# Feed-forward phase of the hybrid block: reordering the gate/up and down projections over hidden groups, with the transposed operands that go through the deferred queue

A Trainium2 kernel in Tile, reviewed for correctness before it was run.

## The reference

~~~python
import jax, jax.numpy as jnp
from jax import lax
import numpy as np
D_MODEL = 2048
BATCH = 1
SEQ = 256
DEPTH = 1
N_HEADS_A = D_MODEL // 256
HEAD_DIM_A = 128
WIDTH_A = N_HEADS_A * HEAD_DIM_A
MOBA_BLOCK = 256
MOBA_TOPK = 3
Q_CHUNK = 128
SGU_WIDTH = D_MODEL // 2
SGU_GROUPS = 8
SGU_GROUP_DIM = SGU_WIDTH // SGU_GROUPS
SGU_CHUNK = 128
N_MEM = 256
N_HEADS_M = 4
HEAD_DIM_M = D_MODEL // 8
WIDTH_M = N_HEADS_M * HEAD_DIM_M
D_FF = -(-8 * D_MODEL // (3 * 256)) * 256
N_BRANCH = 3
W_IN_COLS = 3 * WIDTH_A + 2 * SGU_WIDTH + WIDTH_M + N_BRANCH * D_MODEL
SPLITS = [WIDTH_A, 2 * WIDTH_A, 3 * WIDTH_A, 3 * WIDTH_A + SGU_WIDTH,
          3 * WIDTH_A + 2 * SGU_WIDTH, 3 * WIDTH_A + 2 * SGU_WIDTH + WIDTH_M]
NEG_INF = -1e30
EPS = 1e-6
kernel_name = 'hybrid_moba_gmlp_memxattn_block'
def rmsnorm(x, g):
    xf = x.astype(jnp.float32)
    y = xf * lax.rsqrt(jnp.mean(xf * xf, axis=-1, keepdims=True) + EPS)
    return (y * g.astype(jnp.float32)).astype(x.dtype)
def alibi_slopes(n_heads):
    return 2.0 ** (-8.0 * jnp.arange(1, n_heads + 1, dtype=jnp.float32) / n_heads)
def moba_attention(q, k, v):
    B, H, S, dh = q.shape
    nb = -(-S // MOBA_BLOCK)
    pad = nb * MOBA_BLOCK - S
    kb = jnp.pad(k, ((0, 0), (0, 0), (0, pad), (0, 0))).reshape(B, H, nb, MOBA_BLOCK, dh)
    vb = jnp.pad(v, ((0, 0), (0, 0), (0, pad), (0, 0))).reshape(B, H, nb, MOBA_BLOCK, dh)
    slopes = alibi_slopes(H)
    q = q * dh ** -0.5
    kmean = jnp.mean(kb.astype(jnp.float32), axis=3)
    gate = jnp.einsum('bhtd,bhnd->bhtn', q.astype(jnp.float32), kmean)
    q_block = jnp.arange(S) // MOBA_BLOCK
    past = jnp.arange(nb)[None, :] < q_block[:, None]
    gate = jnp.where(past, gate, NEG_INF)
    n_sel = min(MOBA_TOPK, nb)
    _, sel = lax.top_k(gate, n_sel)
    nq = S // Q_CHUNK
    qc = jnp.moveaxis(q.reshape(B, H, nq, Q_CHUNK, dh), 2, 0)
    selc = jnp.moveaxis(sel.reshape(B, H, nq, Q_CHUNK, n_sel), 2, 0)
    bi = jnp.arange(B)[:, None, None, None]
    hi = jnp.arange(H)[None, :, None, None]
    def one_chunk(args):
        qi, si, c = args
        t = c * Q_CHUNK + jnp.arange(Q_CHUNK)
        own = (c * Q_CHUNK) // MOBA_BLOCK
        k_sel = kb[bi, hi, si]
        v_sel = vb[bi, hi, si]
        s_pos = si[..., None] * MOBA_BLOCK + jnp.arange(MOBA_BLOCK)
        sc_sel = jnp.einsum('bhqd,bhqnkd->bhqnk', qi, k_sel).astype(jnp.float32)
        dist_sel = (t[None, None, :, None, None] - s_pos).astype(jnp.float32)
        sc_sel = sc_sel - slopes[None, :, None, None, None] * dist_sel
        valid = jnp.arange(n_sel) < own
        sc_sel = jnp.where(valid[:, None], sc_sel, NEG_INF)
        k_own = lax.dynamic_index_in_dim(kb, own, axis=2, keepdims=False)
        v_own = lax.dynamic_index_in_dim(vb, own, axis=2, keepdims=False)
        o_pos = own * MOBA_BLOCK + jnp.arange(MOBA_BLOCK)
        dist_own = (t[:, None] - o_pos[None, :]).astype(jnp.float32)
        sc_own = jnp.einsum('bhqd,bhkd->bhqk', qi, k_own).astype(jnp.float32)
        sc_own = jnp.where(dist_own >= 0, sc_own - slopes[None, :, None, None] * dist_own, NEG_INF)
        sc = jnp.concatenate([sc_sel.reshape(B, H, Q_CHUNK, n_sel * MOBA_BLOCK), sc_own], axis=-1)
        p = jax.nn.softmax(sc, axis=-1).astype(v.dtype)
        p_sel = p[..., :n_sel * MOBA_BLOCK].reshape(B, H, Q_CHUNK, n_sel, MOBA_BLOCK)
        p_own = p[..., n_sel * MOBA_BLOCK:]
        return (jnp.einsum('bhqnk,bhqnkd->bhqd', p_sel, v_sel)
                + jnp.einsum('bhqk,bhkd->bhqd', p_own, v_own))
    out = lax.map(one_chunk, (qc, selc, jnp.arange(nq)))
    return jnp.moveaxis(out, 0, 2).reshape(B, H, S, dh)
def spatial_gating(u, v, g, w_s, b_s):
    B, S, _ = u.shape
    u = jax.nn.gelu(u)
    v = rmsnorm(jax.nn.gelu(v), g)
    nc = S // SGU_CHUNK
    vc = v.reshape(B, nc, SGU_CHUNK, SGU_GROUPS, SGU_GROUP_DIM)
    w = w_s * jnp.tril(jnp.ones((SGU_CHUNK, SGU_CHUNK), dtype=w_s.dtype))
    mixed = jnp.einsum('gts,bnsgc->bntgc', w, vc) + b_s.T[None, None, :, :, None]
    return u * mixed.reshape(B, S, SGU_WIDTH)
def memory_attention(qm, km, vm):
    sc = jnp.einsum('bshd,bmhd->bhsm', qm, km).astype(jnp.float32) * HEAD_DIM_M ** -0.5
    p = jax.nn.softmax(sc, axis=-1).astype(vm.dtype)
    return jnp.einsum('bhsm,bmhd->bshd', p, vm)
def setup_inputs(seed: int = 0) -> dict:
    key = jax.random.key(seed)
    ks = jax.random.split(key, 20)
    f32 = jnp.float32
    def nrm(k, shape, fan_in):
        return jax.random.normal(k, shape, f32) * fan_in ** -0.5
    def gain(k, shape):
        return 1.0 + 0.01 * jax.random.normal(k, shape, f32)
    return {
        'x': jax.random.normal(ks[0], (BATCH, SEQ, D_MODEL), f32),
        'mem': jax.random.normal(ks[1], (BATCH, N_MEM, D_MODEL), f32),
        'g_mix': gain(ks[2], (DEPTH, D_MODEL)),
        'w_in': nrm(ks[3], (DEPTH, D_MODEL, W_IN_COLS), D_MODEL),
        'gq_a': gain(ks[4], (DEPTH, HEAD_DIM_A)),
        'gk_a': gain(ks[5], (DEPTH, HEAD_DIM_A)),
        'g_sgu': gain(ks[6], (DEPTH, SGU_WIDTH)),
        'w_sgu': nrm(ks[7], (DEPTH, SGU_GROUPS, SGU_CHUNK, SGU_CHUNK), SGU_CHUNK),
        'b_sgu': gain(ks[8], (DEPTH, SGU_GROUPS, SGU_CHUNK)),
        'gq_m': gain(ks[9], (DEPTH, HEAD_DIM_M)),
        'gk_m': gain(ks[10], (DEPTH, HEAD_DIM_M)),
        'g_mem': gain(ks[11], (DEPTH, D_MODEL)),
        'w_mem_kv': nrm(ks[12], (DEPTH, D_MODEL, 2 * WIDTH_M), D_MODEL),
        'w_branch': nrm(ks[13], (DEPTH, N_BRANCH, WIDTH_A, D_MODEL), WIDTH_A),
        'w_out': nrm(ks[14], (DEPTH, D_MODEL, D_MODEL), D_MODEL),
        'g_ffn': gain(ks[15], (DEPTH, D_MODEL)),
        'w_gate_up': nrm(ks[16], (DEPTH, D_MODEL, 2 * D_FF), D_MODEL),
        'w_down': nrm(ks[17], (DEPTH, D_FF, D_MODEL), D_FF),
    }
def reference(x, mem, g_mix, w_in, gq_a, gk_a, g_sgu, w_sgu, b_sgu, gq_m, gk_m, g_mem,
              w_mem_kv, w_branch, w_out, g_ffn, w_gate_up, w_down):
    B, S, _ = x.shape
    M = mem.shape[1]
    for l in range(DEPTH):
        h = rmsnorm(x, g_mix[l])
        z = h @ w_in[l]
        qa, ka, va, ub, vb, qm, gates = jnp.split(z, SPLITS, axis=-1)
        qa = rmsnorm(qa.reshape(B, S, N_HEADS_A, HEAD_DIM_A), gq_a[l]).transpose(0, 2, 1, 3)
        ka = rmsnorm(ka.reshape(B, S, N_HEADS_A, HEAD_DIM_A), gk_a[l]).transpose(0, 2, 1, 3)
        va = va.reshape(B, S, N_HEADS_A, HEAD_DIM_A).transpose(0, 2, 1, 3)
        ya = moba_attention(qa, ka, va).transpose(0, 2, 1, 3).reshape(B, S, WIDTH_A)
        yb = spatial_gating(ub, vb, g_sgu[l], w_sgu[l], b_sgu[l])
        kvm = rmsnorm(mem, g_mem[l]) @ w_mem_kv[l]
        km, vm = jnp.split(kvm, 2, axis=-1)
        km = rmsnorm(km.reshape(B, M, N_HEADS_M, HEAD_DIM_M), gk_m[l])
        vm = vm.reshape(B, M, N_HEADS_M, HEAD_DIM_M)
        qm = rmsnorm(qm.reshape(B, S, N_HEADS_M, HEAD_DIM_M), gq_m[l])
        ym = memory_attention(qm, km, vm).reshape(B, S, WIDTH_M)
        ga, gb, gm = jnp.split(jax.nn.sigmoid(gates), N_BRANCH, axis=-1)
        merged = (ga * (ya @ w_branch[l, 0]) + gb * (yb @ w_branch[l, 1])
                  + gm * (ym @ w_branch[l, 2]))
        x = x + merged @ w_out[l]
        hf = rmsnorm(x, g_ffn[l])
        gt, up = jnp.split(hf @ w_gate_up[l], 2, axis=-1)
        x = x + (jax.nn.silu(gt) * up) @ w_down[l]
    return x
_first_inputs = setup_inputs
def setup_inputs(seed=0):
    import zlib
    import numpy as np
    out = dict(_first_inputs(seed))
    spreads = {}
    factors = {'g_mix': 8.0,
     'gq_a': 8.0,
     'gk_a': 8.0,
     'g_sgu': 8.0,
     'b_sgu': 8.0,
     'gq_m': 8.0,
     'gk_m': 8.0,
     'g_mem': 8.0,
     'g_ffn': 8.0}
    for name, (base, spread) in spreads.items():
        noise = np.random.default_rng([zlib.crc32(name.encode()), seed]).standard_normal(out[name].shape)
        drawn = base * np.exp(spread * noise) if base else spread * noise
        out[name] = __import__('jax').numpy.asarray(drawn.astype(out[name].dtype))
    for name, factor in factors.items():
        out[name] = (out[name] * factor).astype(out[name].dtype)
    return out
_narrow_inputs = setup_inputs
def setup_inputs(seed=0):
    out = dict(_narrow_inputs(seed))
    wider = {'gq_a': 5.14,
     'gk_a': 4.36,
     'g_sgu': 8.7,
     'b_sgu': 6.76,
     'gq_m': 4.72,
     'gk_m': 4.47,
     'g_mem': 4.82,
     'g_ffn': 5.66}
    for name, times in wider.items():
        mean = out[name].mean()
        out[name] = (mean + times * (out[name] - mean)).astype(out[name].dtype)
    return out
_drawn_inputs = setup_inputs
def setup_inputs(seed=0):
    import zlib
    import numpy as np
    out = dict(_drawn_inputs(seed))
    spreads = {}
    factors = {}
    for name, (base, spread) in spreads.items():
        noise = np.random.default_rng([zlib.crc32(name.encode()), seed]).standard_normal(out[name].shape)
        drawn = base * np.exp(spread * noise) if base else spread * noise
        out[name] = __import__('jax').numpy.asarray(drawn.astype(out[name].dtype))
    for name, factor in factors.items():
        out[name] = (out[name] * factor).astype(out[name].dtype)
    return out
~~~

## The kernel before

This version read memory that it had not written, or went out of bounds:

~~~text
RuntimeError: Attempt to read data for sbuf tensor actT_11639 (id: 2025) accessed memory that's potentially conflicting with
  - actT_7783 (line 46, id: 1369)
~~~

~~~python
import math
from collections import deque
from contextlib import ExitStack
import concourse.bass as bass
import concourse.tile as tile
from concourse import mybir
from concourse._compat import with_exitstack
F32 = mybir.dt.float32
F32R = mybir.dt.float32r
U16 = mybir.dt.uint16
AF = mybir.ActivationFunctionType
ALU = mybir.AluOpType
AX = mybir.AxisListType
P = 128
S = 256
NT = S // P
D = 2048
KD = D // P
NC = 512
HA = 8
HM = 4
WA = 1024
DFF = 5632
NFF = DFF // NC
EPS = 1e-6
COL_Q, COL_K, COL_V, COL_U, COL_VB, COL_QM, COL_G = 0, 1024, 2048, 3072, 4096, 5120, 6144
NK = 2
GAIN_NAMES = ["g_mem", "g_mix", "g_ffn", "gq_a", "gk_a", "gq_m", "gk_m", "b_sgu"]
GAINS = {"mem": 0, "mix": 16, "ffn": 32, "qa": 48, "ka": 49, "qm": 50, "km": 52, "b": 54}
NGAIN = 62
@with_exitstack
def hybrid_block(ctx: ExitStack, tc: tile.TileContext, x, xT, memr, memT_in, gains, g_sgu, w_sguT, w_in, w_mem_kv,
                 w_branch, w_out, w_gate_up, w_down, out):
    nc = tc.nc
    cp = ctx.enter_context(tc.tile_pool(name="cp", bufs=1))
    big = ctx.enter_context(tc.tile_pool(name="big", bufs=14))
    wk = ctx.enter_context(tc.tile_pool(name="wk", bufs=12))
    wr = ctx.enter_context(tc.tile_pool(name="wr", bufs=6))
    wsp = ctx.enter_context(tc.tile_pool(name="wsp", bufs=4))
    st = ctx.enter_context(tc.tile_pool(name="st", bufs=8))
    tr = ctx.enter_context(tc.tile_pool(name="tr", bufs=2))
    ps_acc = ctx.enter_context(tc.tile_pool(name="ps_acc", bufs=4, space=bass.MemoryType.PSUM))
    ps_tp = ctx.enter_context(tc.tile_pool(name="ps_tp", bufs=2, space=bass.MemoryType.PSUM))
    ps_sm = ctx.enter_context(tc.tile_pool(name="ps_sm", bufs=2, space=bass.MemoryType.PSUM))
    def bigt(shape, dtype=F32, nm="big"):
        return big.tile(shape, dtype, tag="big", name=nm)
    def quad(nm):
        return bigt([P, 2, 4, S], F32R, nm)
    def wkt(nm="wk"):
        return wk.tile([P, NC], F32, tag="wk", name=nm)
    def stt(n, nm="st"):
        return st.tile([P, 16], F32, tag="st", name=nm)[:, :n]
    def acct():
        return ps_acc.tile([P, NC], F32, tag="acc", name="acc")
    def tpt():
        return ps_tp.tile([P, NC], F32, tag="tp", name="tp")
    def smt():
        return ps_sm.tile([P, NC], F32, tag="sm", name="sm")
    def rawt():
        return wr.tile([P, NK * NC], F32, tag="raw", name="raw")
    gT = cp.tile([P, NGAIN], F32, name="gT")
    nc.scalar.dma_start(gT, gains)
    ident = cp.tile([P, P], F32, name="ident")
    nc.gpsimd.memset(ident, 0.0)
    nc.gpsimd.affine_select(out=ident, in_=ident, compare_op=ALU.not_equal, fill=1.0, base=0,
                            pattern=[[-1, P]], channel_multiplier=1)
    mhalf = cp.tile([P, 16], F32, name="mhalf")
    nc.vector.memset(mhalf, -0.5)
    warm = cp.tile([P, 16], F32, name="warm")
    nc.scalar.activation(warm, mhalf, AF.Copy)
    for nm, n, s in (("qa", 1, 128.0 ** -0.5), ("qm", 2, 256.0 ** -0.5), ("b", 8, 0.5)):
        o = GAINS[nm]
        nc.vector.tensor_scalar_mul(gT[:, o:o + n], gT[:, o:o + n], s)
    dist = cp.tile([P, 3 * P], F32, name="dist")
    nc.gpsimd.iota(dist[:, 0:P], pattern=[[-1, P]], base=0, channel_multiplier=1,
                   allow_small_or_imprecise_dtypes=True)
    nc.gpsimd.iota(dist[:, P:3 * P], pattern=[[-1, 2 * P]], base=P, channel_multiplier=1,
                   allow_small_or_imprecise_dtypes=True)
    nc.gpsimd.affine_select(out=dist[:, 0:P], in_=dist[:, 0:P], compare_op=ALU.is_ge, fill=1e33, base=0,
                            pattern=[[-1, P]], channel_multiplier=1)
    nc.gpsimd.affine_select(out=dist[:, P:3 * P], in_=dist[:, P:3 * P], compare_op=ALU.is_ge, fill=1e33, base=P,
                            pattern=[[-1, 2 * P]], channel_multiplier=1)
    def gcol(nm, i=0):
        return gT[:, GAINS[nm] + i:GAINS[nm] + i + 1]
    def rpow(dst, src):
        nc.gpsimd.tensor_tensor(out=dst, in0=src, in1=mhalf[:, :src.shape[1]], op=ALU.pow)
    later, clock = deque(), [0]
    def defer(f, units=1):
        later.append((clock[0] + units, f))
    def tick():
        clock[0] += 1
        if later and later[0][0] < clock[0]:
            later.popleft()[1]()
    def flush():
        while later:
            later.popleft()[1]()
    def split_evac(hi, lo, src, scale):
        if isinstance(scale, float):
            nc.scalar.activation(hi, src, AF.Copy, scale=scale)
        else:
            nc.scalar.activation(hi, src, AF.Identity, scale=scale)
        nc.vector.scalar_tensor_tensor(lo, src, scale, hi.bitcast(F32), op0=ALU.mult, op1=ALU.subtract)
    def split_w(raw, hi, lo):
        nc.scalar.activation(hi, raw, AF.Copy)
        nc.vector.tensor_tensor(out=lo, in0=raw, in1=hi.bitcast(F32), op=ALU.subtract)
    def unit_tiles():
        raw = rawt()
        hi = wsp.tile([P, NK, NC], F32R, tag="whi", name="whi")
        lo = wsp.tile([P, NK, NC], F32R, tag="wlo", name="wlo")
        return raw.rearrange("p (k n) -> p k n", k=NK), hi, lo
    def load_w(src):
        raw, hi, lo = unit_tiles()
        nc.sync.dma_start(raw, src.rearrange("p (k n) -> p k n", k=NK))
        split_w(raw, hi, lo)
        return hi, lo
    def product(src, quads, first=None, last=False):
        accs = [acct() for _ in range(NT)]
        nk = 4 * len(quads)
        def mms(k, t, hi, lo):
            q, i = quads[k // 4], k % NK
            a_hi = q[:, 0, k % 4, t * P:(t + 1) * P]
            a_lo = q[:, 1, k % 4, t * P:(t + 1) * P]
            nc.tensor.matmul(accs[t], a_hi, hi[:, i, :], start=(k == 0), stop=False)
            nc.tensor.matmul(accs[t], a_hi, lo[:, i, :], start=False, stop=False)
            nc.tensor.matmul(accs[t], a_lo, hi[:, i, :], start=False, stop=(k == nk - 1))
        if last:
            units = [load_w(src[u]) for u in range(nk // NK)]
            for t in range(NT):
                for k in range(nk):
                    mms(k, t, *units[k // NK])
            return accs
        for u in range(nk // NK):
            hi, lo = first(u, src[u]) if first else load_w(src[u])
            tick()
            for k in range(u * NK, (u + 1) * NK):
                for t in range(NT):
                    mms(k, t, hi, lo)
        return accs
    def to_quad(nm, tiles, c0=0, scale=None, wait=4):
        q = quad(nm)
        turned = tr.tile([P, 2, 4, S], U16, tag="tr", name="turned")
        for t in range(NT):
            planes = wk.tile([P, 2, NC], U16, tag="wk", name="planes")
            words = tiles[t][:, c0:c0 + NC].bitcast(U16).rearrange("p (n h) -> p h n", h=2)
            nc.vector.tensor_copy(planes, words)
            for h in range(2):
                nc.sync.dma_start_transpose(turned[:, h, :, t * P:(t + 1) * P], planes[:, h, :])
        def join():
            v = tr.tile([P, 4, S], F32, tag="v", name="v", bufs=1)
            nc.scalar.activation(v.bitcast(U16).rearrange("p c (s h) -> p h c s", h=2), turned, AF.Copy)
            if scale is None:
                split_evac(q[:, 0, :, :], q[:, 1, :, :], v, 1.0)
            else:
                for c in range(4):
                    split_evac(q[:, 0, c, :], q[:, 1, c, :], v[:, c, :], scale(c0 // P + c))
        defer(join, wait)
        return q
    def quad_in(src, i, q, g):
        raw = rawt().rearrange("p (c s) -> p c s", c=4)
        nc.sync.dma_start(raw, src[:, 4 * i:4 * (i + 1), :])
        for c in range(4):
            split_evac(q[:, 0, c, :], q[:, 1, c, :], raw[:, c, :], gcol(g, 4 * i + c))
    def row_rstd(stats, r):
        mv = stt(2, "mv")
        nc.vector.bn_aggr(mv, stats)
        ms = stt(1, "ms")
        nc.vector.scalar_tensor_tensor(ms, mv[:, 0:1], mv[:, 0:1], mv[:, 1:2], op0=ALU.mult, op1=ALU.add)
        nc.vector.tensor_scalar_add(ms, ms, EPS)
        rpow(r, ms)
    def rows_rstd(src, nm):
        rs = [cp.tile([P, 1], F32, name=f"rstd_{nm}{t}") for t in range(NT)]
        def go(t):
            stats = st.tile([P, D // NC, 6], F32, tag="bn", name="bn", bufs=4)
            for h in range(2):
                raw = rawt()
                nc.sync.dma_start(raw, src[t * P:(t + 1) * P, h * 2 * NC:(h + 1) * 2 * NC])
                for c in range(2):
                    nc.vector.bn_stats(stats[:, 2 * h + c, :], raw[:, c * NC:(c + 1) * NC])
            row_rstd(stats, rs[t])
        for t in range(NT):
            defer(lambda t=t: go(t))
        return rs
    def head_norm(acc, rstd, hd):
        nh = NC // hd
        y = wkt("y")
        nc.scalar.activation(y, acc, AF.Identity, scale=rstd)
        sq = wkt("sq")
        nc.scalar.activation(sq, acc, AF.Square, scale=rstd)
        ss = stt(nh, "ss")
        nc.vector.tensor_reduce(out=ss, in_=sq.rearrange("p (h d) -> p h d", h=nh), axis=AX.X, op=ALU.add)
        nc.vector.tensor_scalar(ss, ss, 1.0 / hd, EPS, op0=ALU.mult, op1=ALU.add)
        r = stt(nh, "r")
        rpow(r, ss)
        y3 = y.rearrange("p (h d) -> p h d", h=nh)
        nc.vector.tensor_tensor(out=y3, in0=y3, in1=r[:, :, None].to_broadcast([P, nh, hd]), op=ALU.mult)
        return y
    def heads_T(dst, y, c0, t, hd, g):
        ps = tpt().rearrange("p (c s) -> p c s", c=4)
        for c in range(4):
            nc.tensor.transpose(ps[:, c, :], y[:, c * P:(c + 1) * P], ident)
        nj = hd // P
        for j in range(nj):
            nc.scalar.activation(dst[:, c0 + j:c0 + 4:nj, t * P:(t + 1) * P], ps[:, j:4:nj, :], AF.Identity,
                                 scale=gcol(g, j))
    def heads(dst, accs, rs, n, hd, g):
        for t in range(NT):
            y = head_norm(accs[t], rs[t], hd)
            defer(lambda y=y, t=t: heads_T(dst, y, 4 * n, t, hd, g), 2)
    memT = [quad("memT") for _ in range(4)]
    def first(u, src):
        if u:
            if u % 2 == 0:
                quad_in(memT_in, u // 2, memT[u // 2], "mem")
            return load_w(src)
        raw, hi, lo = unit_tiles()
        q, mraw = memT[0], rawt().rearrange("p (c s) -> p c s", c=4)
        src = src.rearrange("p (k n) -> p k n", k=NK)
        nc.sync.dma_start(mraw[:, 0, :], memT_in[:, 0, :])
        nc.sync.dma_start(raw[:, 0, :], src[:, 0, :])
        nc.sync.dma_start(raw[:, 1, :], src[:, 1, :])
        nc.sync.dma_start(mraw[:, 1:4, :], memT_in[:, 1:4, :])
        for c in range(4):
            split_evac(q[:, 0, c, :], q[:, 1, c, :], mraw[:, c, :], gcol("mem", c))
            if c < NK:
                split_w(raw[:, c, :], hi[:, c, :], lo[:, c, :])
        return hi, lo
    kmT = bigt([P, 2 * HM, S], F32, "kmT")
    vm = bigt([P, NT, WA], F32, "vm")
    hT = [quad("hT") for _ in range(4)]
    accs = product(w_mem_kv[0], memT, first=first)
    rstd_m = rows_rstd(memr, "m")
    defer(lambda: heads(kmT, accs, rstd_m, 0, 256, "km"))
    accs1 = product(w_mem_kv[1], memT)
    heads(kmT, accs1, rstd_m, 1, 256, "km")
    for i in range(4):
        defer(lambda i=i: quad_in(xT, i, hT[i], "mix"))
    rstd = rows_rstd(x, "x")
    for n in range(2):
        vaccs = product(w_mem_kv[2 + n], memT)
        for t in range(NT):
            nc.scalar.activation(vm[:, t, n * NC:(n + 1) * NC], vaccs[t], AF.Identity, scale=rstd_m[t])
    flush()
    qmT = bigt([P, 2 * HM, S], F32, "qmT")
    for n in range(2):
        accs = product(w_in[COL_QM // NC + n], hT)
        heads(qmT, accs, rstd, n, 256, "qm")
    def softmax_rows(sc, parts):
        n = len(parts)
        mx, sm, rs = stt(n, "mx"), stt(n, "sum"), stt(n, "rs")
        for i, (a, b) in enumerate(parts):
            nc.vector.tensor_reduce(out=mx[:, i:i + 1], in_=sc[:, a:b], axis=AX.X, op=ALU.max, negate=True)
        for i, (a, b) in enumerate(parts):
            nc.scalar.activation(sc[:, a:b], sc[:, a:b], AF.Exp, bias=mx[:, i:i + 1], accum_out=sm[:, i:i + 1])
        nc.vector.reciprocal(rs, sm)
        for i, (a, b) in enumerate(parts):
            nc.vector.tensor_scalar_mul(sc[:, a:b], sc[:, a:b], rs[:, i:i + 1])
    def pipelined(n, stages):
        for step in range(n + len(stages) - 1):
            for i, f in enumerate(stages):
                if 0 <= step - i < n:
                    defer(lambda f=f, j=step - i: f(j))
    yM = [quad("yM") for _ in range(2)]
    sc_m, pT_m = {}, {}
    def mem_scores(h):
        ps = smt()
        for t in range(NT):
            for j in range(2):
                nc.tensor.matmul(ps[:, t * S:(t + 1) * S], qmT[:, 2 * h + j, t * P:(t + 1) * P],
                                 kmT[:, 2 * h + j, :], start=(j == 0), stop=(j == 1))
        sc_m[h] = sc = wkt("sc")
        nc.scalar.activation(sc, ps, AF.Copy)
        softmax_rows(sc, [(0, S), (S, 2 * S)])
    def mem_turn(h):
        sc = sc_m.pop(h)
        pt = tpt().rearrange("p (m s) -> p m s", m=2)
        for m in range(2):
            for t in range(NT):
                nc.tensor.transpose(pt[:, m, t * P:(t + 1) * P], sc[:, t * S + m * P:t * S + (m + 1) * P], ident)
        pT_m[h] = pT = wkt("pT").rearrange("p (m s) -> p m s", m=2)
        nc.vector.tensor_copy(pT, pt)
    def mem_values(h):
        pT = pT_m.pop(h)
        pv = smt().rearrange("p (j s) -> p j s", j=2)
        for j in range(2):
            for m in range(2):
                nc.tensor.matmul(pv[:, j, :], vm[:, m, h * 256 + j * P:h * 256 + (j + 1) * P], pT[:, m, :],
                                 start=(m == 0), stop=(m == 1))
        q, c = yM[h // 2], 2 * (h % 2)
        split_evac(q[:, 0, c:c + 2, :], q[:, 1, c:c + 2, :], pv, 1.0)
    pipelined(HM, (mem_scores, mem_turn, mem_values))
    qT = bigt([P, HA, S], F32, "qT")
    kT = bigt([P, HA, S], F32, "kT")
    va = bigt([P, NT, WA], F32, "va")
    for dst, col, g in ((qT, COL_Q, "qa"), (kT, COL_K, "ka")):
        for n in range(2):
            accs = product(w_in[col // NC + n], hT)
            heads(dst, accs, rstd, n, P, g)
    for n in range(2):
        accs = product(w_in[COL_V // NC + n], hT)
        for t in range(NT):
            nc.scalar.activation(va[:, t, n * NC:(n + 1) * NC], accs[t], AF.Identity, scale=rstd[t])
    yA = [quad("yA") for _ in range(2)]
    sc_a, pT_a = {}, {}
    def scores(h):
        ps = smt()
        nc.tensor.matmul(ps[:, 0:P], qT[:, h, 0:P], kT[:, h, 0:P], start=True, stop=True)
        nc.tensor.matmul(ps[:, P:3 * P], qT[:, h, P:S], kT[:, h, :], start=True, stop=True)
        sc_a[h] = sc = wkt("sc")
        nc.vector.scalar_tensor_tensor(sc[:, :3 * P], dist, -(2.0 ** (-8.0 * (h + 1) / HA)), ps[:, :3 * P],
                                       op0=ALU.mult, op1=ALU.add)
        softmax_rows(sc, [(0, P), (P, 3 * P)])
    def turn(h):
        sc = sc_a.pop(h)
        pt = tpt()
        for b in range(3):
            nc.tensor.transpose(pt[:, b * P:(b + 1) * P], sc[:, b * P:(b + 1) * P], ident)
        pT_a[h] = pT = wkt("pT")
        nc.vector.tensor_copy(pT[:, :3 * P], pt[:, :3 * P])
    def values(h):
        pT = pT_a.pop(h)
        pv = smt()[:, :S]
        nc.tensor.matmul(pv, va[:, 0, h * P:(h + 1) * P], pT[:, 0:S], start=True, stop=False)
        nc.tensor.matmul(pv[:, P:S], va[:, 1, h * P:(h + 1) * P], pT[:, S:S + P], start=False, stop=True)
        q, c = yA[h // 4], h % 4
        split_evac(q[:, 0, c, :], q[:, 1, c, :], pv, 1.0)
    pipelined(HA, (scores, turn, values))
    wsT = bigt([P, 8, P], F32, "wsT")
    nc.sync.dma_start(wsT, w_sguT)
    nc.gpsimd.affine_select(out=wsT, in_=wsT, compare_op=ALU.is_ge, fill=0.0, base=0,
                            pattern=[[0, 8], [1, P]], channel_multiplier=-1)
    g_bc = bigt([P, WA], F32, "g_bc")
    nc.sync.dma_start(g_bc, g_sgu.to_broadcast([P, WA]))
    C0 = math.sqrt(2.0 / math.pi)
    def gelu2(dst, acc, rs):
        y = wkt("y")
        nc.scalar.activation(y, acc, AF.Identity, scale=rs)
        sq = wkt("sq")
        nc.scalar.activation(sq, acc, AF.Square, scale=rs)
        nc.vector.tensor_scalar(sq, sq, 0.044715, 1.0, op0=ALU.mult, op1=ALU.add)
        nc.vector.tensor_tensor(out=sq, in0=sq, in1=y, op=ALU.mult)
        nc.scalar.activation(sq, sq, AF.Tanh, scale=C0)
        nc.vector.scalar_tensor_tensor(dst, sq, 1.0, y, op0=ALU.add, op1=ALU.mult)
    vb = bigt([P, NT, WA], F32, "vb")
    ss_v = [cp.tile([P, 2], F32, name=f"ssv{t}") for t in range(NT)]
    for n in range(2):
        accs = product(w_in[COL_VB // NC + n], hT)
        for t in range(NT):
            v2 = vb[:, t, n * NC:(n + 1) * NC]
            gelu2(v2, accs[t], rstd[t])
            sq = wkt("sq")
            nc.scalar.activation(sq, v2, AF.Square, accum_out=ss_v[t][:, n:n + 1])
    for t in range(NT):
        r = stt(2, "rv")
        nc.vector.tensor_tensor(out=r[:, 0:1], in0=ss_v[t][:, 0:1], in1=ss_v[t][:, 1:2], op=ALU.add)
        nc.vector.tensor_scalar(r[:, 0:1], r[:, 0:1], 0.25 / WA, EPS, op0=ALU.mult, op1=ALU.add)
        rpow(r[:, 1:2], r[:, 0:1])
        nc.vector.tensor_scalar_mul(r[:, 1:2], r[:, 1:2], 0.25)
        nc.vector.scalar_tensor_tensor(vb[:, t, :], vb[:, t, :], r[:, 1:2], g_bc, op0=ALU.mult, op1=ALU.mult)
    ub = bigt([P, NT, WA], F32, "ub")
    yB = [None, None]
    def mix(n, t):
        ps = smt()
        for c in range(4):
            g = 4 * n + c
            nc.tensor.matmul(ps[:, c * P:(c + 1) * P], wsT[:, g, :], vb[:, t, g * P:(g + 1) * P],
                             start=True, stop=True)
        for c in range(4):
            g = 4 * n + c
            u = ub[:, t, g * P:(g + 1) * P]
            nc.vector.scalar_tensor_tensor(u, ps[:, c * P:(c + 1) * P], gcol("b", g), u, op0=ALU.add, op1=ALU.mult)
    for n in range(2):
        accs = product(w_in[COL_U // NC + n], hT)
        for t in range(NT):
            gelu2(ub[:, t, n * NC:(n + 1) * NC], accs[t], rstd[t])
        for t in range(NT):
            defer(lambda n=n, t=t: mix(n, t), 2)
        yB[n] = to_quad("yB", [ub[:, t, :] for t in range(NT)], n * NC)
    mT = []
    for n in range(D // NC):
        gates = []
        for b in range(3):
            accs = product(w_in[(COL_G + b * D) // NC + n], hT)
            gs = []
            for t in range(NT):
                g = wkt("gate")
                nc.scalar.activation(g, accs[t], AF.Sigmoid, scale=rstd[t])
                gs.append(g)
            gates.append(gs)
        if n == 0:
            flush()
        for i, (b, yq) in enumerate(((0, yA), (2, yM), (1, yB))):
            accs = product(w_branch[b, n], yq)
            for t in range(NT):
                nc.vector.tensor_tensor(out=gates[b][t], in0=accs[t], in1=gates[b][t], op=ALU.mult)
                if i:
                    nc.vector.tensor_tensor(out=gates[0][t], in0=gates[0][t], in1=gates[b][t], op=ALU.add)
        mT.append(to_quad("mT", gates[0]))
    xr = [bigt([P, D], F32, f"xr{t}") for t in range(NT)]
    for t in range(NT):
        nc.sync.dma_start(xr[t], x[t * P:(t + 1) * P, :])
    x2T = []
    bn2 = [st.tile([P, D // NC, 6], F32, tag="bn", name="bn", bufs=4) for _ in range(NT)]
    for n in range(D // NC):
        accs = product(w_out[n], mT)
        for t in range(NT):
            xc = xr[t][:, n * NC:(n + 1) * NC]
            nc.vector.tensor_tensor(out=xc, in0=xc, in1=accs[t], op=ALU.add)
            nc.vector.bn_stats(bn2[t][:, n, :], xc)
        x2T.append(to_quad("x2T", xr, n * NC, lambda ch: gcol("ffn", ch)))
    rstd2 = [cp.tile([P, 1], F32, name=f"rstd2_{t}") for t in range(NT)]
    for t in range(NT):
        row_rstd(bn2[t], rstd2[t])
    groups = [range(0, 3), range(3, 6), range(6, 9), range(9, NFF)]
    for gi, grp in enumerate(groups):
        actT = []
        for j in grp:
            accs = product(w_gate_up[j], x2T)
            gs = []
            for t in range(NT):
                g = wkt("g")
                nc.scalar.activation(g, accs[t], AF.Sigmoid, scale=rstd2[t])
                nc.vector.scalar_tensor_tensor(g, accs[t], rstd2[t], g, op0=ALU.mult, op1=ALU.mult)
                gs.append(g)
            accs = product(w_gate_up[NFF + j], x2T)
            for t in range(NT):
                nc.vector.scalar_tensor_tensor(gs[t], accs[t], rstd2[t], gs[t], op0=ALU.mult, op1=ALU.mult)
            actT.append(to_quad("actT", gs))
        u0 = 4 * grp[0] // NK
        for n in range(D // NC):
            end = gi == len(groups) - 1
            accs = product(w_down[n, u0:u0 + 4 * len(grp) // NK], actT, last=end and n == D // NC - 1)
            for t in range(NT):
                xc = xr[t][:, n * NC:(n + 1) * NC]
                for h in (range(2) if end and n == D // NC - 1 else (slice(None),)):
                    h = h if isinstance(h, slice) else slice(h * S, (h + 1) * S)
                    nc.vector.tensor_tensor(out=xc[:, h], in0=xc[:, h], in1=accs[t][:, h], op=ALU.add)
                    if end:
                        nc.sync.dma_start(out[t * P:(t + 1) * P, n * NC:(n + 1) * NC][:, h], xc[:, h])
    flush()
def kernel(**inputs):
    import numpy as _np
    import concourse.bacc as _bacc
    import concourse.tile as _tile
    from concourse import mybir as _mybir
    from concourse.bass_utils import run_bass_kernel_spmd as _run
    def columns(a):
        return a.reshape(-1, P).T
    def turned(a):
        return a.reshape(S, KD, P).transpose(2, 1, 0)
    def units(w):
        k, n = w.shape
        return w.reshape(k // (NK * P), NK, P, n // NC, NC).transpose(3, 0, 2, 1, 4).reshape(
            n // NC, k // (NK * P), P, NK * NC)
    a = {k: _np.asarray(v) for k, v in inputs.items()}
    ins = {
        "x": a["x"][0],
        "xT": turned(a["x"][0]),
        "mem": a["mem"][0],
        "memT": turned(a["mem"][0]),
        "gains": _np.concatenate([columns(a[nm][0]) for nm in GAIN_NAMES], axis=1),
        "g_sgu": a["g_sgu"],
        "w_sguT": a["w_sgu"][0].transpose(2, 0, 1),
        "w_in": units(a["w_in"][0]),
        "w_mem_kv": units(a["w_mem_kv"][0]),
        "w_branch": _np.stack([units(w) for w in a["w_branch"][0]]),
        "w_out": units(a["w_out"][0]),
        "w_gate_up": units(a["w_gate_up"][0]),
        "w_down": units(a["w_down"][0]),
    }
    nc = _bacc.Bacc("TRN2", target_bir_lowering=False, num_devices=1)
    arrays, args = {}, []
    for name, v in ins.items():
        v = _np.ascontiguousarray(v)
        arrays[f"in_{name}_dram"] = v
        args.append(nc.dram_tensor(f"in_{name}_dram", v.shape, _mybir.dt.from_np(v.dtype), kind="ExternalInput").ap())
    args.append(nc.dram_tensor("out_0_dram", (S, D), _mybir.dt.float32, kind="ExternalOutput").ap())
    with _tile.TileContext(nc) as tc:
        hybrid_block(tc, *args)
    r = _run(nc, [arrays], core_ids=[0])
    return r.results[0]["out_0_dram"].reshape(1, S, D)
~~~

## The change

The feed-forward loop is split into `hidden(grp)`, which computes the gated activations of a group of hidden chunks and starts turning them into split quads, and `back(grp, actT)`, which multiplies them by `w_down` and adds into the residual rows. The down projection of each group is held until the next group's gate and up projections have been issued. The deferred join of every `actT` quad then has many weight units in which to run before a matmul reads it. The last group follows the down projection of the group before it, and its final product keeps the row-by-row order that lets output stores start early.

~~~diff
--- before.py
+++ after.py
@@ -410,10 +410,10 @@
     rstd2 = [cp.tile([P, 1], F32, name=f"rstd2_{t}") for t in range(NT)]
     for t in range(NT):
         row_rstd(bn2[t], rstd2[t])
     groups = [range(0, 3), range(3, 6), range(6, 9), range(9, NFF)]
-    for gi, grp in enumerate(groups):
-        actT = []
+    def hidden(grp):
+        quads = []
         for j in grp:
             accs = product(w_gate_up[j], x2T)
             gs = []
             for t in range(NT):
@@ -423,20 +423,29 @@
                 gs.append(g)
             accs = product(w_gate_up[NFF + j], x2T)
             for t in range(NT):
                 nc.vector.scalar_tensor_tensor(gs[t], accs[t], rstd2[t], gs[t], op0=ALU.mult, op1=ALU.mult)
-            actT.append(to_quad("actT", gs))
+            quads.append(to_quad("actT", gs))
+        return quads
+    def back(grp, actT):
         u0 = 4 * grp[0] // NK
+        end = grp is groups[-1]
         for n in range(D // NC):
-            end = gi == len(groups) - 1
-            accs = product(w_down[n, u0:u0 + 4 * len(grp) // NK], actT, last=end and n == D // NC - 1)
+            fin = end and n == D // NC - 1
+            accs = product(w_down[n, u0:u0 + 4 * len(grp) // NK], actT, last=fin)
             for t in range(NT):
                 xc = xr[t][:, n * NC:(n + 1) * NC]
-                for h in (range(2) if end and n == D // NC - 1 else (slice(None),)):
-                    h = h if isinstance(h, slice) else slice(h * S, (h + 1) * S)
+                for h in (slice(0, S), slice(S, NC)) if fin else (slice(None),):
                     nc.vector.tensor_tensor(out=xc[:, h], in0=xc[:, h], in1=accs[t][:, h], op=ALU.add)
                     if end:
                         nc.sync.dma_start(out[t * P:(t + 1) * P, n * NC:(n + 1) * NC][:, h], xc[:, h])
+    held = None
+    for grp in groups:
+        quads = hidden(grp)
+        if held:
+            back(*held)
+        held = (grp, quads)
+    back(*held)
     flush()
 def kernel(**inputs):
     import numpy as _np
     import concourse.bacc as _bacc
~~~

## The check

The check is the build for the chip, then a run in the instruction-level simulator with its race detector on. The run must end, and the outputs must be finite and agree with the reference within bounds. The ways it can end:

A. it passes
B. a data race: two accesses to the same memory (SBUF, PSUM or DRAM) that nothing orders, a PSUM bank conflict among them
C. a semaphore race: a wait that different increments can meet, or an increment or clear that is not ordered with a wait and can change what the wait sees
D. deadlock or hang: instructions wait on each other for ever, whether the build finds the cycle, the simulator stops, or the run times out
E. NaN or inf turns up in an output or on the way
F. wrong values: finite, but they differ from the reference by more than the check allows
G. a read of memory that was never written or still holds another tile's data, or an access out of bounds
H. the build refuses the kernel: no space, an operand or instruction that the hardware rules do not allow, or a check of the builder such as low-precision accumulation
I. the chip stops the program with an error

## The review, before the run

**The earlier read of an unwritten quad.** `tick()` pops an entry once `later[0][0] < clock[0]`, so a join with `wait=4` runs on the fifth tick.
- Before the change, the last group had two quads, hence four units per `w_down` product. Its second quad was read at u=2, on the third tick, before its join. The three-quad groups read their third quad at u=4, exactly on the fifth tick.
- Now the order is hidden 0, hidden 1, back 0, hidden 2, back 1, hidden 3, back 2, back 3.
- Every last quad of a group has at least 24 ticks before its reader. Chunk 10 joins on tick 5 of `back(groups[2])`, which has 4 × 6 ticks. This fault is closed.
- `x2T[3]` and `mT[3]` join on tick 5 and are first read at u=6, on tick 7.

**Slots.**
- In the feed-forward phase the live `big` tiles peak at two `xr`, four `x2T` and six `actT`, which is 12 of 14. Group 0 is fully read by back 0 before group 2 writes.
- `turned` has two buffers, one to_quad per 16 ticks.
- `last=True` holds 8/2 = 4 units, and `whi` and `wlo` have four slots each.
- Accumulators use two of four banks per product. No cycle over slots appears.

**Indices.**
- `u0` is 0, 6, 12, 18 with lengths 6, 6, 6, 4, which covers all 22 units.
- `grp is groups[-1]` holds because `held` carries the same range object.
- The conditional tuple of slices parses correctly and covers columns 0 to 511.

**Residual order.** The `planes` copies of `xr` for `x2T` are emitted after the `w_out` add and before any `back` add, so the order is right. `xr` updates stay in group order, and each output store follows the final add.

**PSUM.** Each `accs[t]` has its own bank, with `start` only at k=0. Groups sharing a score bank run one after another on disjoint columns. The second matmul in `values` accumulates on columns already written. This fits the start-flag rule in the Trainium skill's "PSUM — Partial Sum Buffer".

**Attention.** With S equal to MOBA_BLOCK, only the causal own-block term survives. The slopes, the 1e33 mask and the folded q scale agree with the reference.

**Spatial gating: the place of least trust.** The loop that builds `yB` does, in this order:
- `gelu2(ub[...], accs[t], rstd[t])`, which writes 2·gelu(u) into `ub`;
- `defer(lambda n=n, t=t: mix(n, t), 2)`, which only queues the mixing;
- `yB[n] = to_quad("yB", [ub[:, t, :] ...], n * NC)`.

`to_quad` defers only `join`. Its `nc.vector.tensor_copy(planes, words)` and the transposing DMAs are issued at the call. No `tick()` lies between the `defer` and that copy, so the copy reads `ub` before `mix` has been traced.

Tile orders accesses by trace order, so the later in-place write `scalar_tensor_tensor(u, ps..., gcol("b", g), u, ...)` becomes a write after that read. Nothing reads `ub` again. The result of `mix`, with `w_sgu`, `b_sgu` and the normalised `vb`, is therefore discarded.

`flush()` at n == 0 does not help. `join` reads `turned`, which was filled from the unmixed values.

The size of the error is large. The reference has yb = gelu(u)·mixed, with `b_sgu` near 8 and a spatial term of several units. The kernel passes 2·gelu(u), so the gate is a constant 2 where it should be about 8 with wide variation. The error goes through `w_branch[1]`, `w_out`, the second norm and the feed-forward layer.

All values stay finite, every byte read is written, and every access is ordered. Neither the race detector nor the NaN fill would notice. The earlier run stopped on the unwritten `actT` read, so its failure says nothing about output values.

**Other uses of the queue.** `mT` and `x2T` take already computed rows. Score, turn and value stages queue behind the head transposes they need. `rstd_m` is queued ahead of its first `heads`. These are safe.

Chances: A 5, B 1, C 1, D 2, E 1, F 86, G 3, H 1, I 0.

Forecast: F

## The result

The version gave wrong values.

~~~text
output 0 (1, 256, 2048): relative error 9.078e-01 (under 2e-2 is asked for); farthest at (0, 240, 851): 27.010025024414062 for 301.6289367675781
~~~

## The repair

A later version passed the same check. Against the failing version:

~~~diff
--- before.py
+++ after.py
@@ -139,12 +139,13 @@
     def to_quad(nm, tiles, c0=0, scale=None, wait=4):
         q = quad(nm)
         turned = tr.tile([P, 2, 4, S], U16, tag="tr", name="turned")
-        for t in range(NT):
-            planes = wk.tile([P, 2, NC], U16, tag="wk", name="planes")
-            words = tiles[t][:, c0:c0 + NC].bitcast(U16).rearrange("p (n h) -> p h n", h=2)
-            nc.vector.tensor_copy(planes, words)
-            for h in range(2):
-                nc.sync.dma_start_transpose(turned[:, h, :, t * P:(t + 1) * P], planes[:, h, :])
+        def turn_planes():
+            for t in range(NT):
+                planes = wk.tile([P, 2, NC], U16, tag="wk", name="planes")
+                words = tiles[t][:, c0:c0 + NC].bitcast(U16).rearrange("p (n h) -> p h n", h=2)
+                nc.vector.tensor_copy(planes, words)
+                for h in range(2):
+                    nc.sync.dma_start_transpose(turned[:, h, :, t * P:(t + 1) * P], planes[:, h, :])
         def join():
             v = tr.tile([P, 4, S], F32, tag="v", name="v", bufs=1)
             nc.scalar.activation(v.bitcast(U16).rearrange("p c (s h) -> p h c s", h=2), turned, AF.Copy)
@@ -153,6 +154,7 @@
             else:
                 for c in range(4):
                     split_evac(q[:, 0, c, :], q[:, 1, c, :], v[:, c, :], scale(c0 // P + c))
+        defer(turn_planes)
         defer(join, wait)
         return q
     def quad_in(src, i, q, g):
~~~

## Which parts matter

Each of these was run through the same check:

- only the part of the repair at lines 142 to 147 (from `for t in range(NT):`) of the failing version: was refused by the build ("  line 487, in kernel: with _tile.TileContext(nc) as tc:")

## Why

The fault is in the spatial-gating loop, in lines that the reviewed change does not touch. After `gelu2(ub[:, t, n * NC:(n + 1) * NC], accs[t], rstd[t])`, `ub` holds 2·gelu(u). The mixing is only queued, by `defer(lambda n=n, t=t: mix(n, t), 2)`. The next statement is `yB[n] = to_quad("yB", [ub[:, t, :] for t in range(NT)], n * NC)`.

In the failing version `to_quad` queued only its `join`. The loop with `nc.vector.tensor_copy(planes, words)` and `nc.sync.dma_start_transpose(...)` ran at the call. Neither `tick()` nor `flush()` stands between the `defer` and that loop, so no `mix` can have run yet.

The trace order for each n is therefore:
1. `gelu2` writes `ub`.
2. The `planes` copies read `ub`, and the transposes fill `turned`.
3. `mix` later multiplies into `ub` in place, through `u`.
4. `join` builds `yB[n]` from `turned`, which holds the unmixed values.

Dependencies follow the order in which instructions are traced, so the write in `mix` is made to wait for the copy's read. Nothing reads `ub` after that, and the result of `mix` is lost.

The 0.5 on "b" and the 0.25 on the norm of `vb` make the intended factor half of `mixed`, which cancels the 2 in `ub`. Without it the branch is 2·gelu(u) instead of gelu(u)·mixed, with `b_sgu` near 8 and a spatial term of similar size. Everything stays finite, ordered and written, so only the comparison objects: a relative error of 9.078e-01, with 27.01 for 301.63 at the worst element.

The repair has two pieces, and both are needed. The first wraps the copy and transpose loop in `turn_planes`. The second, `defer(turn_planes)`, puts it on the queue.

The queue is first-in first-out, and `tick()` looks only at its head. `turn_planes` thus runs after both `mix` entries, although it carries 1 unit and they carry 2. With nothing ahead of them, the two `mix` calls run on ticks 3 and 4, `turn_planes` on tick 5 and `join` on tick 6. A backlog delays all four but keeps their order, and the `flush()` at n == 0 comes before `yB` is read. The copy now reads the mixed `ub`, so this is a cure.

The run of the first piece alone shows that it does not suffice without the second. There `turn_planes` is defined but never called, so nothing writes `turned` while `join` still reads it. The build refused it on the `with _tile.TileContext(nc) as tc:` line. The printed text gives no reason, so the link to the unwritten tile is an inference from the code. The second piece alone was not run; it would name an undefined function.

No line of the repair is unrelated, but the deferral matters only for `yB`. The `mT`, `x2T` and `actT` calls pass rows whose writers are already traced, so for them it is only a delay. The reordering into `hidden` and `back` is kept in the version that passed. The earlier version had the same gating lines but stopped on the `actT` read, so its run showed nothing of the output.

## On a chip

Yes: the emitted program itself copies `ub` before the mixing, and the dependencies Tile derives enforce that order, so a chip would also return wrong finite values without an error. This rests on the code; no chip run is shown.

## The review in hindsight

The review was right in cause and letter. The deciding step was to split `to_quad` into what runs at the call and what is queued ("`to_quad` defers only `join`"), and then to look for a `tick()` between the `defer` of `mix` and the copy. It also saw that the `flush()` at n == 0 could not help, because `join` reads `turned`. It noted too that the earlier failure had stopped the run before any output value was known, so that failure could not vouch for the unchanged lines.

One supporting figure is too wide. "One to_quad per 16 ticks" holds for `actT`, where gate and up products take 8 units each. The `x2T` calls come every 8 ticks, since each `w_out` product has 8 units. This did not affect the forecast.

## What to carry to other kernels

When a helper runs part of its work at the call and queues the rest, check each input of the immediate part against everything still in the queue. A queued in-place update followed by an immediate read can give a legal, ordered program that uses the old value; of the checks run here, only the comparison with the reference showed it. When a change clears an error that stopped the run early, review the untouched code upstream as well, because its values have not been checked. In a first-in first-out queue, the order of the calls to `defer` decides who runs first, not the delay counts.
